# Attention scores moved to split float32r products, with the two components of a head on separate halves of the PE rows

A Trainium2 kernel in Tile, reviewed for correctness before it was run.

## The reference

~~~python
import math
import jax, jax.numpy as jnp
from jax import lax
import numpy as np
D_MODEL = 1024
BATCH = 1
SEQ = 512
DEPTH = 2
N_MIXERS = 2
N_ATTN_LAYERS = (DEPTH + 1) // 2
N_GMLP_LAYERS = DEPTH // 2
D_FF = 2816
DIFF_HEADS = 8
DIFF_HEAD_DIM = D_MODEL // DIFF_HEADS // 2
DIFF_V_DIM = 2 * DIFF_HEAD_DIM
DIFF_QK_WIDTH = DIFF_HEADS * 2 * DIFF_HEAD_DIM
DIFF_V_WIDTH = DIFF_HEADS * DIFF_V_DIM
Q_BLOCK = 128
GMLP_HALF = 2 * D_MODEL
GMLP_GROUPS = 8
GMLP_CHUNK = 128
RMS_EPS = 1e-6
LN_EPS = 1e-5
kernel_name = "hybrid_diffattn_chunked_sgu_macaron"
def _rmsnorm(x, g):
    xf = x.astype(jnp.float32)
    y = xf * lax.rsqrt(jnp.mean(xf * xf, axis=-1, keepdims=True) + RMS_EPS)
    return (y * g.astype(jnp.float32)).astype(x.dtype)
def _layernorm(x, g, b):
    xf = x.astype(jnp.float32)
    mu = jnp.mean(xf, axis=-1, keepdims=True)
    xc = xf - mu
    var = jnp.mean(xc * xc, axis=-1, keepdims=True)
    y = xc * lax.rsqrt(var + LN_EPS) * g.astype(jnp.float32) + b.astype(jnp.float32)
    return y.astype(x.dtype)
def _swiglu_ffn(x, w_gate_up, w_down):
    g, u = jnp.split(x @ w_gate_up, 2, axis=-1)
    return (jax.nn.silu(g) * u) @ w_down
def _lambda_init(layer_idx):
    return 0.8 - 0.6 * math.exp(-0.3 * layer_idx)
def _diff_attention(h, w_in, w_out, q_norm, k_norm, lq1, lk1, lq2, lk2, subln, lam_init):
    B, S, _ = h.shape
    H, d, dv = DIFF_HEADS, DIFF_HEAD_DIM, DIFF_V_DIM
    q, k, v = jnp.split(h @ w_in, [DIFF_QK_WIDTH, 2 * DIFF_QK_WIDTH], axis=-1)
    q = _rmsnorm(q.reshape(B, S, H, 2, d), q_norm) * (d ** -0.5)
    k = _rmsnorm(k.reshape(B, S, H, 2, d), k_norm)
    v = v.reshape(B, S, H, dv)
    lam = (jnp.exp(jnp.sum(lq1.astype(jnp.float32) * lk1.astype(jnp.float32)))
           - jnp.exp(jnp.sum(lq2.astype(jnp.float32) * lk2.astype(jnp.float32)))
           + lam_init)
    outs = []
    for i in range(S // Q_BLOCK):
        L = (i + 1) * Q_BLOCK
        q_blk = q[:, i * Q_BLOCK:L]
        s = jnp.einsum('bqhcd,bkhcd->bhcqk', q_blk, k[:, :L]).astype(jnp.float32)
        qpos = i * Q_BLOCK + jnp.arange(Q_BLOCK)
        kpos = jnp.arange(L)
        mask = kpos[None, :] <= qpos[:, None]
        p = jax.nn.softmax(jnp.where(mask, s, -jnp.inf), axis=-1)
        a = (p[:, :, 0] - lam * p[:, :, 1]).astype(v.dtype)
        outs.append(jnp.einsum('bhqk,bkhe->bqhe', a, v[:, :L]))
    o = jnp.concatenate(outs, axis=1)
    o = _rmsnorm(o, subln) * (1.0 - lam_init)
    return o.reshape(B, S, DIFF_V_WIDTH) @ w_out
def _chunked_sgu(h, w_in, b_in, ln_g, ln_b, w_s, b_s, w_out, b_out):
    B, S, _ = h.shape
    z = jax.nn.gelu(h @ w_in + b_in, approximate=False)
    u, v = jnp.split(z, 2, axis=-1)
    v = _layernorm(v, ln_g, ln_b)
    nc = S // GMLP_CHUNK
    gc = GMLP_HALF // GMLP_GROUPS
    v = v.reshape(B, nc, GMLP_CHUNK, GMLP_GROUPS, gc)
    causal = jnp.tril(jnp.ones((GMLP_CHUNK, GMLP_CHUNK), dtype=bool))
    w = jnp.where(causal, w_s, 0.0)
    s = jnp.einsum('gts,bnsgc->bntgc', w, v) + jnp.transpose(b_s)[None, None, :, :, None]
    gated = u * s.reshape(B, S, GMLP_HALF)
    return gated @ w_out + b_out
def setup_inputs(seed: int = 0) -> dict:
    key = jax.random.key(seed)
    ks = jax.random.split(key, 32)
    f32 = jnp.float32
    nrm = lambda k, shape, scale: jax.random.normal(k, shape, f32) * scale
    gain = lambda k, shape: 1.0 + 0.02 * jax.random.normal(k, shape, f32)
    NA, NG = N_ATTN_LAYERS, N_GMLP_LAYERS
    return {
        "x": jax.random.normal(ks[0], (BATCH, SEQ, D_MODEL), f32),
        "ffn1_norm": gain(ks[1], (DEPTH, D_MODEL)),
        "ffn1_w_gate_up": nrm(ks[2], (DEPTH, D_MODEL, 2 * D_FF), D_MODEL ** -0.5),
        "ffn1_w_down": nrm(ks[3], (DEPTH, D_FF, D_MODEL), D_FF ** -0.5),
        "mix_norm": gain(ks[4], (DEPTH, D_MODEL)),
        "ffn2_norm": gain(ks[5], (DEPTH, D_MODEL)),
        "ffn2_w_gate_up": nrm(ks[6], (DEPTH, D_MODEL, 2 * D_FF), D_MODEL ** -0.5),
        "ffn2_w_down": nrm(ks[7], (DEPTH, D_FF, D_MODEL), D_FF ** -0.5),
        "attn_w_in": nrm(ks[8], (NA, D_MODEL, 2 * DIFF_QK_WIDTH + DIFF_V_WIDTH), D_MODEL ** -0.5),
        "attn_w_out": nrm(ks[9], (NA, DIFF_V_WIDTH, D_MODEL), DIFF_V_WIDTH ** -0.5),
        "attn_q_norm": gain(ks[10], (NA, DIFF_HEAD_DIM)),
        "attn_k_norm": gain(ks[11], (NA, DIFF_HEAD_DIM)),
        "attn_lambda_q1": nrm(ks[12], (NA, DIFF_HEAD_DIM), 0.1),
        "attn_lambda_k1": nrm(ks[13], (NA, DIFF_HEAD_DIM), 0.1),
        "attn_lambda_q2": nrm(ks[14], (NA, DIFF_HEAD_DIM), 0.1),
        "attn_lambda_k2": nrm(ks[15], (NA, DIFF_HEAD_DIM), 0.1),
        "attn_subln": gain(ks[16], (NA, DIFF_V_DIM)),
        "gmlp_w_in": nrm(ks[17], (NG, D_MODEL, 2 * GMLP_HALF), D_MODEL ** -0.5),
        "gmlp_b_in": nrm(ks[18], (NG, 2 * GMLP_HALF), 0.02),
        "gmlp_ln_g": gain(ks[19], (NG, GMLP_HALF)),
        "gmlp_ln_b": nrm(ks[20], (NG, GMLP_HALF), 0.02),
        "gmlp_w_s": nrm(ks[21], (NG, GMLP_GROUPS, GMLP_CHUNK, GMLP_CHUNK), 0.5 * GMLP_CHUNK ** -0.5),
        "gmlp_b_s": gain(ks[22], (NG, GMLP_GROUPS, GMLP_CHUNK)),
        "gmlp_w_out": nrm(ks[23], (NG, GMLP_HALF, D_MODEL), GMLP_HALF ** -0.5),
        "gmlp_b_out": nrm(ks[24], (NG, D_MODEL), 0.02),
    }
def reference(x, ffn1_norm, ffn1_w_gate_up, ffn1_w_down, mix_norm, ffn2_norm, ffn2_w_gate_up,
              ffn2_w_down, attn_w_in, attn_w_out, attn_q_norm, attn_k_norm, attn_lambda_q1,
              attn_lambda_k1, attn_lambda_q2, attn_lambda_k2, attn_subln, gmlp_w_in, gmlp_b_in,
              gmlp_ln_g, gmlp_ln_b, gmlp_w_s, gmlp_b_s, gmlp_w_out, gmlp_b_out):
    for i in range(DEPTH):
        x = x + 0.5 * _swiglu_ffn(_rmsnorm(x, ffn1_norm[i]), ffn1_w_gate_up[i], ffn1_w_down[i])
        h = _rmsnorm(x, mix_norm[i])
        j = i // N_MIXERS
        if i % N_MIXERS == 0:
            x = x + _diff_attention(h, attn_w_in[j], attn_w_out[j], attn_q_norm[j], attn_k_norm[j],
                                    attn_lambda_q1[j], attn_lambda_k1[j], attn_lambda_q2[j],
                                    attn_lambda_k2[j], attn_subln[j], _lambda_init(i))
        else:
            x = x + _chunked_sgu(h, gmlp_w_in[j], gmlp_b_in[j], gmlp_ln_g[j], gmlp_ln_b[j],
                                 gmlp_w_s[j], gmlp_b_s[j], gmlp_w_out[j], gmlp_b_out[j])
        x = x + 0.5 * _swiglu_ffn(_rmsnorm(x, ffn2_norm[i]), ffn2_w_gate_up[i], ffn2_w_down[i])
    return x
_first_inputs = setup_inputs
def setup_inputs(seed=0):
    import zlib
    import numpy as np
    out = dict(_first_inputs(seed))
    spreads = {}
    factors = {'ffn1_norm': 4.045,
     'ffn2_norm': 6.298,
     'attn_q_norm': 3.806,
     'attn_k_norm': 4.125,
     'attn_lambda_q2': 8.0,
     'attn_subln': 13.327,
     'gmlp_b_in': 5.564,
     'gmlp_ln_g': 64.0,
     'gmlp_ln_b': 64.0,
     'gmlp_b_s': 52.304,
     'gmlp_b_out': 34.592}
    for name, (base, spread) in spreads.items():
        noise = np.random.default_rng([zlib.crc32(name.encode()), seed]).standard_normal(out[name].shape)
        drawn = base * np.exp(spread * noise) if base else spread * noise
        out[name] = __import__('jax').numpy.asarray(drawn.astype(out[name].dtype))
    for name, factor in factors.items():
        out[name] = (out[name] * factor).astype(out[name].dtype)
    return out
_narrow_inputs = setup_inputs
def setup_inputs(seed=0):
    out = dict(_narrow_inputs(seed))
    wider = {'gmlp_ln_g': 8.78, 'gmlp_ln_b': 8.38, 'gmlp_b_s': 3.73, 'gmlp_b_out': 3.74}
    for name, times in wider.items():
        mean = out[name].mean()
        out[name] = (mean + times * (out[name] - mean)).astype(out[name].dtype)
    return out
_drawn_inputs = setup_inputs
def setup_inputs(seed=0):
    import zlib
    import numpy as np
    out = dict(_drawn_inputs(seed))
    spreads = {}
    factors = {}
    for name, (base, spread) in spreads.items():
        noise = np.random.default_rng([zlib.crc32(name.encode()), seed]).standard_normal(out[name].shape)
        drawn = base * np.exp(spread * noise) if base else spread * noise
        out[name] = __import__('jax').numpy.asarray(drawn.astype(out[name].dtype))
    for name, factor in factors.items():
        out[name] = (out[name] * factor).astype(out[name].dtype)
    return out
~~~

## The kernel before

This version passed the check below.

~~~python
import math
from contextlib import ExitStack
import concourse.bass as bass
import concourse.tile as tile
from concourse import mybir
from concourse.masks import make_identity
from concourse._compat import with_exitstack
F32 = mybir.dt.float32
F32R = mybir.dt.float32r
BF16 = mybir.dt.bfloat16
I32 = mybir.dt.int32
AF = mybir.ActivationFunctionType
ALU = mybir.AluOpType
AX = mybir.AxisListType
P = 128
S = 512
NT = S // P
D = 1024
KT = D // P
FF = 2816
FT = FF // P
FH = FT // 2
H = 8
HD = 64
G = 8
RMS_EPS = 1e-6
LN_EPS = 1e-5
LAM_INIT = 0.8 - 0.6 * math.exp(-0.3 * 0)
MASK = -1e30
RSQRT_MAGIC = float(0x5F3759DF)
C_GAIN = 0
C_BOUT = 48
C_SUBLN = 56
C_QN = 57
C_KN = 58
C_BU = 59
C_LAM = 75
N_SMALL = C_LAM + 4 * HD
DOWN_CUT = 6
O_BUFS = 4
U_BUFS = 4
QK_BUFS = 5
BANKS = {"pp": 4, "ps": 3, "po": 1}
HOP = 0.2
END = "end"
@with_exitstack
def kernel_body(
    ctx: ExitStack,
    tc: tile.TileContext,
    xT: bass.AP,
    small: bass.AP,
    gate_up: bass.AP,
    down: bass.AP,
    w_qk: bass.AP,
    w_v: bass.AP,
    w_ao: bass.AP,
    w_gv: bass.AP,
    w_gu: bass.AP,
    w_go: bass.AP,
    w_s: bass.AP,
    b_s: bass.AP,
    b_in: bass.AP,
    ln_g: bass.AP,
    ln_b: bass.AP,
    out: bass.AP,
):
    nc = tc.nc
    const = ctx.enter_context(tc.tile_pool(name="const", bufs=1))
    acts = ctx.enter_context(tc.tile_pool(name="acts", bufs=1))
    wraw = ctx.enter_context(tc.tile_pool(name="wraw", bufs=2))
    wsplit = ctx.enter_context(tc.tile_pool(name="wsplit", bufs=5))
    stat = ctx.enter_context(tc.tile_pool(name="stat", bufs=2))
    psum = ctx.enter_context(tc.tile_pool(name="psum", bufs=8, space=bass.MemoryType.PSUM))
    def bank(name, tag="ps"):
        return psum.tile([P, 512], F32, tag=tag, name=name, bufs=BANKS[tag])
    sm = const.tile([P, N_SMALL], F32, name="sm")
    x = [acts.tile([P, S], F32, name=f"x{k}") for k in range(KT)]
    xh = [acts.tile([P, S], F32R, name=f"xh{k}") for k in range(KT)]
    xl = [acts.tile([P, S], F32R, name=f"xl{k}") for k in range(KT)]
    ident = const.tile([P, P], F32, name="ident")
    make_identity(nc, ident)
    ident_b = const.tile([P, P], BF16, name="ident_b")
    make_identity(nc, ident_b)
    mask_b = const.tile([P, P], BF16, name="mask_b")
    nc.gpsimd.memset(mask_b, 0.0)
    nc.gpsimd.affine_select(
        out=mask_b, in_=mask_b, compare_op=ALU.is_ge, fill=MASK, base=0,
        pattern=[[-1, P]], channel_multiplier=1,
    )
    ones = const.tile([P, P], F32, name="ones")
    nc.vector.memset(ones, 1.0)
    ones_r = const.tile([P, P], F32R, name="ones_r")
    nc.scalar.activation(ones_r, ones, AF.Copy)
    def f32(ap):
        return ap.bitcast(F32)
    def load(src, n, name):
        raw = wraw.tile([P, 2048], F32, tag="raw", name=name)
        nc.sync.dma_start(raw[:, :n], src)
        return raw
    def split(raw, lo, n, name):
        wh = wsplit.tile([P, 1024], F32R, tag="wh", name=name + "h")
        wl = wsplit.tile([P, 1024], F32R, tag="wl", name=name + "l")
        nc.scalar.activation(wh[:, :n], raw[:, lo:lo + n], AF.Copy)
        nc.vector.tensor_tensor(wl[:, :n], raw[:, lo:lo + n], f32(wh[:, :n]), op=ALU.subtract)
        return wh, wl
    def mm3(ps, sh, sl, mh, ml, start, stop):
        nc.tensor.matmul(ps, sh, mh, start=start, stop=False)
        nc.tensor.matmul(ps, sh, ml, start=False, stop=False)
        nc.tensor.matmul(ps, sl, mh, start=False, stop=stop)
    def rsqrt(v, n, name):
        y = stat.tile([P, n], F32, tag=f"rs_y{n}", name=name + "y")
        t = stat.tile([P, n], F32, tag=f"rs_t{n}", name=name + "t")
        nc.vector.tensor_scalar(
            y.bitcast(I32), v.bitcast(I32), -0.5, RSQRT_MAGIC, op0=ALU.mult, op1=ALU.add
        )
        for _ in range(3):
            nc.vector.tensor_tensor(t, y, y, op=ALU.mult)
            nc.vector.scalar_tensor_tensor(t, t, -0.5, v, op0=ALU.mult, op1=ALU.mult)
            nc.vector.scalar_tensor_tensor(y, t, 1.5, y, op0=ALU.add, op1=ALU.mult)
        return y
    class Norm:
        def __init__(self, layer, kind, name):
            self.g0 = C_GAIN + (layer * 3 + kind) * KT
            self.name = name
            self.acc = stat.tile([P, S], F32, tag="sqacc", name=name + "acc", bufs=1)
        def add(self, k):
            self.halves(k)
            self.square(k)
        def halves(self, k):
            g = sm[:, self.g0 + k:self.g0 + k + 1]
            nc.scalar.activation(xh[k], x[k], AF.Copy, scale=g)
            nc.vector.scalar_tensor_tensor(xl[k], x[k], g, f32(xh[k]), op0=ALU.mult, op1=ALU.subtract)
        def square(self, k):
            if k == 0:
                nc.scalar.activation(self.acc, x[k], AF.Square)
            else:
                sq = stat.tile([P, S], F32, tag="sq", name=f"{self.name}sq{k}")
                nc.scalar.activation(sq, x[k], AF.Square)
                nc.vector.tensor_tensor(self.acc, self.acc, sq, op=ALU.add)
        def rstd(self):
            ps = bank(self.name + "ss", "po")
            for n in range(NT):
                nc.tensor.matmul(
                    ps[:, n:n + 1], self.acc[:, n * P:(n + 1) * P], ones[:, 0:1], start=True, stop=True
                )
            v = stat.tile([P, NT], F32, tag="rs_v4", name=self.name + "v")
            nc.vector.tensor_scalar(v, ps[:, :NT], 1.0 / D, RMS_EPS, op0=ALU.mult, op1=ALU.add)
            return rsqrt(v, NT, self.name)
        def rows(self, r):
            rh = stat.tile([P, NT], F32R, tag="rh", name=self.name + "rh")
            rl = stat.tile([P, NT], F32, tag="rl", name=self.name + "rl")
            nc.vector.tensor_scalar(rh, r, 1.0, None, op0=ALU.mult)
            nc.vector.tensor_tensor(rl, r, f32(rh), op=ALU.subtract)
            ps = bank(self.name + "rb", "po")
            for part, half in ((f32(rh), "h"), (rl, "l")):
                dg = stat.tile([P, NT, P], F32R, tag="sq", name=f"{self.name}dg{half}")
                nc.vector.tensor_tensor(
                    dg,
                    ident.unsqueeze(1).broadcast_to([P, NT, P]),
                    part.unsqueeze(2).broadcast_to([P, NT, P]),
                    op=ALU.mult,
                )
                nc.tensor.matmul(
                    ps, ones_r, dg.rearrange("p a b -> p (a b)"), start=(half == "h"), stop=(half == "l")
                )
            rb = stat.tile([P, S], F32, tag="rb", name=self.name + "rbs", bufs=1)
            nc.scalar.activation(rb, ps, AF.Copy)
            return rb
    def begin(norm):
        raw = wraw.tile([P, 2048], F32, tag="raw", name="w0")
        cuts = [(0, 1), (1, 2), (2, 4), (4, 6), (6, 8)]
        for a, b in cuts:
            for k in range(a, b):
                nc.sync.dma_start(x[k], xT[k])
            nc.sync.dma_start(raw[:, a * 256:b * 256], gate_up[0, 0][:, a * 256:b * 256])
        nc.sync.dma_start(sm[:, C_BOUT:], small[:, C_BOUT:])
        parts = [
            [wsplit.tile([P, 1024], F32R, tag=t, name=f"w0{q}{t}") for t in ("wh", "wl")] for q in range(2)
        ]
        for a, b in cuts:
            wh, wl = parts[a // 4]
            src, dst = raw[:, a * 256:b * 256], slice(a % 4 * 256, (a % 4 + b - a) * 256)
            norm.halves(a)
            nc.scalar.activation(wh[:, dst], src, AF.Copy)
            nc.vector.tensor_tensor(wl[:, dst], src, f32(wh[:, dst]), op=ALU.subtract)
            for k in range(a + 1, b):
                norm.halves(k)
        for k in range(KT):
            norm.square(k)
        return parts
    def ffn(layer, which, norm, nxt):
        f = layer * 2 + which
        nm = f"f{f}"
        with ExitStack() as c:
            hp = c.enter_context(tc.tile_pool(name=nm + "h", bufs=1, reuse_waits="tile"))
            tp = c.enter_context(tc.tile_pool(name=nm + "t", bufs=2, reuse_waits="tile"))
            def gated(j, jj, ps):
                gt = tp.tile([P, S], F32, tag="gt", name=f"{nm}g{j}")
                nc.vector.tensor_tensor(gt, ps[0], rb, op=ALU.mult)
                nc.scalar.activation(gt, gt, AF.Silu)
                ut = tp.tile([P, S], F32, tag="ut", name=f"{nm}u{j}")
                nc.vector.tensor_tensor(ut, ps[1], rb, op=ALU.mult)
                nc.vector.tensor_tensor(ut, ut, gt, op=ALU.mult)
                a = hp.tile([P, S], F32R, tag=f"hh{jj}", name=f"{nm}hh{j}")
                b = hp.tile([P, S], F32R, tag=f"hl{jj}", name=f"{nm}hl{j}")
                nc.scalar.activation(a, ut, AF.Copy)
                nc.vector.tensor_tensor(b, ut, f32(a), op=ALU.subtract)
                hh.append(a)
                hl.append(b)
            first = which == 0 and layer == 0
            rb = None
            for half in range(2):
                hh, hl, late = [], [], []
                for jj in range(FH):
                    j = half * FH + jj
                    if first and j == 0:
                        parts = begin(norm)
                    else:
                        raw = load(gate_up[f, j], 2 * D, f"{nm}gu{j}")
                        parts = [split(raw, q * D, D, f"{nm}w{j}{q}") for q in range(2)]
                    ps = [bank(f"{nm}p{j}{u}", "ps" if first and j == 1 else "pp") for u in range(2)]
                    for k in range(KT):
                        wh, wl = parts[k // 4]
                        for u in range(2):
                            c0 = slice((k % 4 * 2 + u) * P, (k % 4 * 2 + u + 1) * P)
                            mm3(ps[u], wh[:, c0], wl[:, c0], xh[k], xl[k], k == 0, k == KT - 1)
                        if rb is None and jj == first:
                            if k == 3:
                                r = norm.rstd()
                            elif k == KT - 1:
                                rb = norm.rows(r)
                    late.append((j, jj, ps))
                    if rb is not None:
                        for unit in late:
                            gated(*unit)
                        late = []
                for m in range(KT):
                    raw = load(down[f, half, m], FH * P, f"{nm}d{half}{m}")
                    parts = [
                        split(raw, 0, DOWN_CUT * P, f"{nm}dw{half}{m}a"),
                        split(raw, DOWN_CUT * P, (FH - DOWN_CUT) * P, f"{nm}dw{half}{m}b"),
                    ]
                    pt = bank(f"{nm}dp{half}{m}", "pp")
                    for k in range(FH):
                        wh, wl = parts[k // DOWN_CUT]
                        c0 = slice((k % DOWN_CUT) * P, (k % DOWN_CUT + 1) * P)
                        mm3(pt, wh[:, c0], wl[:, c0], hh[k], hl[k], k == 0, k == FH - 1)
                    nc.vector.scalar_tensor_tensor(x[m], pt, 0.5, x[m], op0=ALU.mult, op1=ALU.add)
                    if half == 1:
                        if nxt is not None:
                            nxt.add(m)
                        else:
                            nc.sync.dma_start(out[m], x[m])
    class Weights:
        def __init__(self, srcs):
            self.srcs, self.raws, self.parts, self.ready = srcs, {}, {}, {}
        def fetch(self, i):
            if i < len(self.srcs) and i not in self.raws:
                self.raws[i] = load(self.srcs[i][1], 2048, f"{self.srcs[i][0]}r")
        def use(self, p):
            for q in range(p, p + 3):
                if q < 2 * len(self.srcs) and q not in self.parts:
                    self.fetch(q // 2)
                    self.parts[q] = split(self.raws[q // 2], q % 2 * 1024, 1024, f"{self.srcs[q // 2][0]}s{q % 2}")
                    self.ready[q] = yield 0, [("A", 0.95), ("D", 1.14)], False
            self.fetch((p + 2) // 2 + 1)
            yield 0, [], self.ready[p]
    def interleave(tasks):
        done, state, sent, now = {}, {}, {}, 0.0
        clock = {"A": 0.0, "D": 0.0}
        todo = list(tasks)
        while todo:
            best, first = None, None
            for task in todo:
                name, after, gen = task
                if any(d.lstrip("<") not in done for d in after):
                    continue
                at = max([state.get(name, 0.0)] + [done[d] for d in after if d[0] != "<"])
                if at <= now:
                    best = task
                    break
                if first is None or at < first:
                    first = at
            if best is None:
                now = first
                continue
            name, after, gen = best
            try:
                products, chain, wait = gen.send(sent.get(name))
            except StopIteration:
                done[name] = max(now, state.get(name, 0.0))
                todo.remove(best)
                continue
            now += products
            t = now
            for e, d in chain:
                t = max(t + HOP, clock[e]) + d
                clock[e] = t
            sent[name] = t
            if wait == END:
                done[name] = t + HOP
                todo.remove(best)
            else:
                state[name] = t + HOP if wait is True else max(now, wait or 0.0)
    def project(weights, p, nm, norm, rr, taken):
        ps = [bank(f"{nm}p{n}", "pp") for n in range(NT)]
        def products(k, n):
            wh, wl = weights.parts[p + k // 2]
            c0, t0 = slice(k % 2 * 512, (k % 2 + 1) * 512), slice(n * P, (n + 1) * P)
            mm3(ps[n], xh[k][:, t0], xl[k][:, t0], wh[:, c0], wl[:, c0], k == 0, k == KT - 1)
        for k in range(KT - 2):
            if k % 2 == 0:
                yield from weights.use(p + k // 2)
            for n in range(NT):
                products(k, n)
                if n % 2 == 1:
                    yield 1.3, [], False
        if not rr:
            rr["r"] = norm.rstd()
        yield from weights.use(p + 3)
        for n in range(NT):
            products(KT - 2, n)
            products(KT - 1, n)
            yield 1.3, taken(n, ps[n]), False
    def attention(norm, nxt):
        with ExitStack() as c:
            a2 = c.enter_context(tc.tile_pool(name="a2", bufs=2, reuse_waits="tile"))
            kg = const.tile([P, 1], F32, name="kg")
            nc.vector.tensor_scalar(
                kg, sm[:, C_KN:C_KN + 1], sm[:, C_QN:C_QN + 1], HD ** -0.5, op0=ALU.mult, op1=ALU.mult
            )
            sg = const.tile([P, 1], F32, name="sg")
            nc.vector.tensor_scalar(sg, sm[:, C_SUBLN:C_SUBLN + 1], 1.0 - LAM_INIT, None, op0=ALU.mult)
            lq = sm[:, C_LAM:C_LAM + 4 * HD].rearrange("p (a b d) -> p a b d", a=2, b=2)
            lp = const.tile([P, 2, HD], F32, name="lp")
            nc.vector.tensor_tensor(lp, lq[:, :, 0, :], lq[:, :, 1, :], op=ALU.mult)
            ls = const.tile([P, 2], F32, name="ls")
            nc.vector.reduce_sum(ls, lp, axis=AX.X)
            nc.scalar.activation(ls, ls, AF.Exp)
            nlam = const.tile([P, 1], F32, name="nlam")
            nc.vector.tensor_tensor(nlam, ls[:, 1:2], ls[:, 0:1], op=ALU.subtract)
            nc.vector.tensor_scalar(nlam, nlam, -LAM_INIT, None, op0=ALU.add)
            order = [("qk", 0), ("v", 0), ("qk", 1), ("qk", 2), ("qk", 3), ("v", 1)] + [("w", hp) for hp in range(4)]
            srcs, where = [], {}
            for w, i in order:
                where[w, i] = 2 * len(srcs)
                if w == "w":
                    srcs.append((f"aw{i}", w_ao[i]))
                else:
                    srcs += [(f"a{w}{i}{t}", (w_qk if w == "qk" else w_v)[i, t]) for t in range(2)]
            weights = Weights(srcs)
            rr = {}
            qks, ssqs, kts, rqs, vts, ocs, sms, es, ats, ons, outs = {}, {}, {}, {}, {}, {}, {}, {}, {}, {}, {}
            def qk_block(hp):
                nm = f"qk{hp}"
                ssqs[hp] = stat.tile([P, NT, 8], F32, tag="ssq", name=nm + "ssq")
                def taken(n, ps):
                    sq = stat.tile([P, S], F32, tag="sq", name=f"{nm}sq{n}")
                    nc.scalar.activation(sq, ps, AF.Square)
                    qks[hp, n] = a2.tile([P, 512], F32, tag="qk", name=f"{nm}n{n}", bufs=QK_BUFS)
                    nc.scalar.activation(qks[hp, n], ps, AF.Copy)
                    nc.vector.reduce_sum(ssqs[hp][:, n, :], sq.rearrange("p (g d) -> p g d", d=HD), axis=AX.X)
                    return [("A", 1.0), ("D", 0.6)]
                yield from project(weights, where["qk", hp], nm, norm, rr, taken)
            def v_block(b):
                vts[b] = a2.tile([P, NT, 512], F32, tag="vt", name=f"vt{b}", bufs=2)
                def taken(n, ps):
                    nc.scalar.activation(vts[b][:, n, :], ps, AF.Copy, scale=rr["r"][:, n:n + 1])
                    return [("A", 0.6)]
                yield from project(weights, where["v", b], f"v{b}", norm, rr, taken)
            def qk_norm(hp):
                nm = f"qk{hp}"
                if "r2" not in rr:
                    r2 = rr["r2"] = const.tile([P, NT], F32, name="r2")
                    nc.vector.tensor_tensor(r2, rr["r"], rr["r"], op=ALU.mult)
                    nc.vector.tensor_scalar(r2, r2, 1.0 / HD, None, op0=ALU.mult)
                rs = stat.tile([P, NT, 8], F32, tag="rsv", name=nm + "rsv")
                nc.vector.tensor_tensor(
                    rs, ssqs[hp], rr["r2"].unsqueeze(2).broadcast_to([P, NT, 8]), op=ALU.mult
                )
                rsf = rs.rearrange("p a b -> p (a b)")
                nc.vector.tensor_scalar(rsf, rsf, RMS_EPS, None, op0=ALU.add)
                y = rsqrt(rsf, NT * 8, nm)
                rq = rqs[hp] = a2.tile([P, NT, 8], F32, tag="rq", name=nm + "rq", bufs=3)
                nc.vector.tensor_tensor(
                    rq, y.rearrange("p (a b) -> p a b", b=8),
                    rr["r"].unsqueeze(2).broadcast_to([P, NT, 8]), op=ALU.mult,
                )
                yield 0, [("D", 2.8)], True
                for n in range(NT):
                    kk = qks[hp, n][:, 256:512].rearrange("p (g d) -> p g d", d=HD)
                    nc.vector.tensor_tensor(
                        kk, kk, rq[:, n, 4:8].unsqueeze(2).broadcast_to([P, 4, HD]), op=ALU.mult
                    )
                yield 0, [("D", 1.3)], END
            def qk_turn(hp):
                nm = f"qk{hp}"
                kts[hp] = {}
                for j in (0, 2, 1, 3):
                    pt = bank(f"{nm}t{j}")
                    for n in range(NT):
                        nc.tensor.transpose(pt[:, n * P:(n + 1) * P], qks[hp, n][:, j * P:(j + 1) * P], ident)
                    st = a2.tile([P, S], F32, tag=f"qkT{j}", name=f"{nm}T{j}", bufs=2)
                    if j < 2:
                        nc.scalar.activation(st, pt, AF.Copy)
                    else:
                        nc.scalar.activation(st, pt, AF.Copy, scale=kg)
                    kts[hp][j] = st
                    yield 0.44, [("A", 0.57)], END if j == 3 else False
            def scores(h, i):
                hp, hh, nm = h // 2, h % 2, f"a{h}"
                qT, kT, rq = kts[hp][hh], kts[hp][2 + hh], rqs[hp]
                if i == 0:
                    sms[h] = stat.tile([P, 2, NT], F32, tag="sums", name=nm + "sums", bufs=4)
                sums = sms[h]
                L = (i + 1) * P
                ee = []
                for cc in range(2):
                    c0 = slice(cc * HD, (cc + 1) * HD)
                    ps = bank(f"{nm}s{i}{cc}")
                    nc.tensor.matmul(ps[:, :L], qT[c0, i * P:L], kT[c0, :L], start=True, stop=False)
                    nc.tensor.matmul(ps[:, i * P:L], ident_b, mask_b, start=False, stop=True)
                    mx = stat.tile([P, 2], F32, tag="mx", name=f"{nm}m{i}{cc}", bufs=8)
                    nc.vector.reduce_max(mx[:, 0:1], ps[:, :L], axis=AX.X)
                    sc = rq[:, i, hh * 2 + cc:hh * 2 + cc + 1]
                    nc.vector.tensor_scalar(mx[:, 1:2], mx[:, 0:1], sc, -1.0, op0=ALU.mult, op1=ALU.mult)
                    e = a2.tile([P, L], F32, tag=f"e{cc}{i}", name=f"{nm}e{i}{cc}", bufs=2 - cc)
                    nc.scalar.activation(
                        e, ps[:, :L], AF.Exp, bias=mx[:, 1:2], scale=sc, accum_out=sums[:, cc, i:i + 1]
                    )
                    ee.append(e)
                cf = stat.tile([P, 1], F32, tag="cf", name=f"{nm}cf{i}", bufs=8)
                nc.vector.reciprocal(cf, sums[:, 1, i:i + 1])
                nc.vector.tensor_scalar(cf, cf, sums[:, 0, i:i + 1], nlam, op0=ALU.mult, op1=ALU.mult)
                nc.vector.scalar_tensor_tensor(ee[0], ee[1], cf, ee[0], op0=ALU.mult, op1=ALU.add)
                es[h, i] = ee[0]
                yield (
                    0.44 * (i + 1) + 0.12,
                    [("D", 0.7 + 0.27 * i), ("A", 0.86 + 0.22 * i), ("D", 0.4), ("D", 0.25 + 0.13 * i)], END,
                )
            def turn(h, i):
                nm, L = f"a{h}", (i + 1) * P
                e = es.pop((h, i))
                pt = bank(f"{nm}at{i}")
                for j in range(i + 1):
                    nc.tensor.transpose(pt[:, j * P:(j + 1) * P], e[:, j * P:(j + 1) * P], ident)
                at = a2.tile([P, L], F32, tag=f"at{i}", name=f"{nm}atT{i}", bufs=1)
                nc.scalar.activation(at, pt[:, :L], AF.Copy)
                ats[h, i] = at
                yield 0.11 * (i + 1), [("A", 0.25 + 0.09 * i)], END
            def values(h, i):
                at = ats.pop((h, i))
                if i == 0:
                    ocs[h] = bank(f"a{h}o", "po")
                for j in range(i + 1):
                    nc.tensor.matmul(
                        ocs[h][:, i * P:(i + 1) * P], at[:, j * P:(j + 1) * P],
                        vts[h // 4][:, j, h % 4 * P:(h % 4 + 1) * P],
                        start=(j == 0), stop=(j == i),
                    )
                yield 0.22 * (i + 1), [], END
            def head_norm(h):
                nm, sums = f"a{h}", sms.pop(h)
                oc = a2.tile([P, S], F32, tag="on", name=nm + "on", bufs=2)
                nc.scalar.activation(oc, ocs.pop(h), AF.Copy)
                sq = stat.tile([P, S], F32, tag="sq", name=nm + "sq")
                nc.scalar.activation(sq, oc, AF.Square)
                ss = stat.tile([P, NT], F32, tag="oss", name=nm + "ss")
                nc.vector.reduce_sum(ss, sq.rearrange("p (n e) -> p n e", e=P), axis=AX.X)
                yield 0, [("A", 1.0), ("D", 0.6)], True
                r0 = stat.tile([P, NT], F32, tag="or0", name=nm + "r0")
                nc.vector.reciprocal(r0, sums[:, 0, :])
                v = stat.tile([P, NT], F32, tag="ov", name=nm + "v")
                nc.vector.tensor_tensor(v, ss, r0, op=ALU.mult)
                nc.vector.tensor_tensor(v, v, r0, op=ALU.mult)
                nc.vector.tensor_scalar(v, v, 1.0 / P, RMS_EPS, op0=ALU.mult, op1=ALU.add)
                y = rsqrt(v, NT, nm)
                nc.vector.tensor_tensor(y, y, r0, op=ALU.mult)
                on = oc.rearrange("p (n e) -> p n e", e=P)
                nc.vector.tensor_tensor(on, on, y.unsqueeze(2).broadcast_to([P, NT, P]), op=ALU.mult)
                ons[h] = on
                yield 0, [("D", 3.4)], END
            def head_turn(h):
                nm, on = f"a{h}", ons.pop(h)
                pt = bank(nm + "ot")
                for n in range(NT):
                    nc.tensor.transpose(pt[:, n * P:(n + 1) * P], on[:, n, :], ident)
                oh = a2.tile([P, S], F32R, tag="oh", name=nm + "oh", bufs=O_BUFS)
                ol = a2.tile([P, S], F32R, tag="ol", name=nm + "ol", bufs=O_BUFS)
                nc.scalar.activation(oh, pt, AF.Copy, scale=sg)
                nc.vector.scalar_tensor_tensor(ol, pt, sg, f32(oh), op0=ALU.mult, op1=ALU.subtract)
                outs[h] = (oh, ol)
                yield 0.44, [("A", 0.57), ("D", 0.66)], END
            def out_part(hp):
                last = order[-1] == ("w", hp)
                for m in range(KT):
                    p = where["w", hp] + m // 4
                    if m % 4 == 0:
                        yield from weights.use(p)
                    wh, wl = weights.parts[p]
                    pt = bank(f"aop{hp}{m}", "pp")
                    for k in range(2):
                        c0 = slice((m % 4 * 2 + k) * P, (m % 4 * 2 + k + 1) * P)
                        oh, ol = outs[hp * 2 + k]
                        mm3(pt, wh[:, c0], wl[:, c0], oh, ol, k == 0, k == 1)
                    nc.vector.tensor_tensor(x[m], pt, x[m], op=ALU.add)
                    if last:
                        nxt.add(m)
                        yield 1.3, [("D", 0.6), ("A", 1.1), ("D", 1.3)], False
                    else:
                        yield 1.3, [("D", 0.6)], False
            tasks = []
            for hp in range(4):
                after = [f"z{hp}"] + ([f"<s{h}.3" for h in (2 * hp - 4, 2 * hp - 3)] if hp >= 2 else [])
                tasks.append((f"t{hp}", after, qk_turn(hp)))
                tasks.append((f"z{hp}", [f"qk{hp}"], qk_norm(hp)))
                for h in (2 * hp, 2 * hp + 1):
                    for i in range(NT):
                        q = h * NT + i
                        at = lambda d: [f"{(q - d) // NT}.{(q - d) % NT}"] if q >= d else []
                        tasks.append((f"p{h}.{i}", [f"e{h}.{i}", f"v{h // 4}"] + [f"<p{t}" for t in at(1)]
                                      + ([f"<n{h - 1}"] if h >= 1 else []), values(h, i)))
                        tasks.append((f"e{h}.{i}", [f"s{h}.{i}"] + [f"<p{t}" for t in at(NT)]
                                      + [f"<e{t}" for t in at(1)], turn(h, i)))
                        tasks.append((f"s{h}.{i}", [f"t{hp}"] + [f"<e{t}" for t in at(2 * NT)]
                                      + [f"<s{t}" for t in at(1)], scores(h, i)))
                    tasks.append((f"n{h}", [f"p{h}.3"], head_norm(h)))
                    tasks.append((f"o{h}", [f"n{h}"] + ([f"w{(h - O_BUFS) // 2}"] if h >= O_BUFS else []),
                                  head_turn(h)))
            prev = []
            for w, i in order:
                if w == "w":
                    tasks.append((f"w{i}", [f"o{2 * i}", f"o{2 * i + 1}"] + prev, out_part(i)))
                else:
                    tasks.append((f"{w}{i}", prev, qk_block(i) if w == "qk" else v_block(i)))
                prev = [f"{w}{i}"]
            interleave(tasks)
    def gmlp(norm, nxt):
        with ExitStack() as c:
            ap = c.enter_context(tc.tile_pool(name="gp", bufs=1, reuse_waits="tile"))
            a2 = c.enter_context(tc.tile_pool(name="g2", bufs=2, reuse_waits="tile"))
            wT = ap.tile([P, G, P], F32, name="wT")
            nc.sync.dma_start(wT, w_s)
            nc.gpsimd.affine_select(
                out=wT, in_=wT, compare_op=ALU.is_ge, fill=0.0, base=0,
                pattern=[[0, G], [1, P]], channel_multiplier=-1,
            )
            bs = ap.tile([P, G, P], F32, name="bs")
            nc.sync.dma_start(bs, b_s.unsqueeze(0).broadcast_to([P, G, P]))
            v32 = [ap.tile([P, 2 * D], F32, name=f"gv{n}") for n in range(NT)]
            st = ap.tile([P, NT, 4, 6], F32, name="lnst")
            mv = ap.tile([P, NT, 2], F32, name="lnmv")
            order = [("v", b) for b in range(4)] + [("u", c) for c in range(8)]
            order += [("w", 0)] + [("u", c) for c in range(8, 12)] + [("w", 1)]
            order += [("u", c) for c in range(12, 16)] + [("w", 2), ("w", 3)]
            srcs, where, pieces = [], {}, 0
            for w, b in order:
                where[w, b] = pieces
                if w == "u":
                    pieces += 1
                    if b % 2 == 0:
                        srcs.append((f"gu{b}", w_gu[b // 2]))
                else:
                    pieces += 4
                    srcs += [(f"g{w}{b}{t}", (w_gv if w == "v" else w_go)[b, t]) for t in range(2)]
            weights = Weights(srcs)
            rr, us, gts = {}, {}, {}
            def row(src, b, tag):
                t = a2.tile([P, 512], F32, tag=tag, name=f"{tag}{b}", bufs=1)
                nc.sync.dma_start(t, src[:, b * 512:(b + 1) * 512].broadcast_to([P, 512]))
                return t
            def v_block(b):
                br = row(b_in, 4 + b, "bin")
                def taken(n, ps):
                    z = v32[n][:, b * 512:(b + 1) * 512]
                    nc.vector.scalar_tensor_tensor(z, ps, rr["r"][:, n:n + 1], br, op0=ALU.mult, op1=ALU.add)
                    nc.scalar.activation(z, z, AF.Gelu)
                    nc.vector.bn_stats(st[:, n, b, :], z)
                    return [("D", 0.66), ("A", 0.5), ("D", 0.6)]
                yield from project(weights, where["v", b], f"gv{b}", norm, rr, taken)
            def u_tile(c):
                if "rb" not in rr:
                    rr["rb"] = norm.rows(rr["r"])
                yield from weights.use(where["u", c])
                wh, wl = weights.parts[where["u", c]]
                ps = bank(f"gup{c}", "pp")
                for k in range(KT):
                    c0 = slice(k * P, (k + 1) * P)
                    mm3(ps, wh[:, c0], wl[:, c0], xh[k], xl[k], k == 0, k == KT - 1)
                    if k % 2 == 1 and k < KT - 1:
                        yield 1.3, [], False
                ut = us[c] = a2.tile([P, S], F32, tag="gut", name=f"gut{c}", bufs=U_BUFS)
                nc.vector.tensor_tensor(ut, ps, rr["rb"], op=ALU.mult)
                nc.scalar.activation(ut, ut, AF.Gelu, bias=sm[:, C_BU + c:C_BU + c + 1])
                yield 1.3, [("D", 0.6), ("A", 0.6)], END
            def layer_norm():
                for n in range(NT):
                    nc.vector.bn_aggr(mv[:, n, :], st[:, n].rearrange("p a b -> p (a b)"))
                v = stat.tile([P, NT], F32, tag="rs_v4", name="lnv")
                nc.vector.tensor_scalar(v, mv[:, :, 1], LN_EPS, None, op0=ALU.add)
                rr["y"] = rsqrt(v, NT, "ln")
                yield 0, [("D", 4.0)], END
            def affine(b):
                gr, lr = row(ln_g, b, "lng"), row(ln_b, b, "lnb")
                for n in range(NT):
                    vv = v32[n][:, b * 512:(b + 1) * 512]
                    nc.vector.scalar_tensor_tensor(vv, vv, mv[:, n, 0:1], gr, op0=ALU.subtract, op1=ALU.mult)
                    nc.vector.scalar_tensor_tensor(vv, vv, rr["y"][:, n:n + 1], lr, op0=ALU.mult, op1=ALU.add)
                    yield 0, [("D", 1.3)], END if n == NT - 1 else True
            def mix(c):
                b, j, g = c // 4, c % 4, c // 2
                if j == 0:
                    gts[b] = (
                        a2.tile([P, 4, S], F32R, tag="gh", name=f"gh{b}"),
                        a2.tile([P, 4, S], F32R, tag="gl", name=f"gl{b}"),
                    )
                gh, gl = (t[:, j, :] for t in gts[b])
                ps = bank(f"gs{c}")
                for n in range(NT):
                    nc.tensor.matmul(
                        ps[:, n * P:(n + 1) * P], v32[n][:, c * P:(c + 1) * P], wT[:, g, :], start=True, stop=True
                    )
                ut = us.pop(c)
                t = a2.tile([P, S], F32, tag="gst", name=f"gst{c}", bufs=1)
                nc.vector.tensor_tensor(
                    t.rearrange("p (n t) -> p n t", t=P), ps.rearrange("p (n t) -> p n t", t=P),
                    bs[:, g, :].unsqueeze(1).broadcast_to([P, NT, P]), op=ALU.add,
                )
                nc.vector.tensor_tensor(ut, ut, t, op=ALU.mult)
                nc.scalar.activation(gh, ut, AF.Copy)
                nc.vector.tensor_tensor(gl, ut, f32(gh), op=ALU.subtract)
                yield 0.87, [("D", 1.2), ("A", 0.5), ("D", 0.6)], END
            def out_part(b):
                gh, gl = gts[b]
                for m in range(KT):
                    p = where["w", b] + m // 2
                    if m % 2 == 0:
                        yield from weights.use(p)
                    wh, wl = weights.parts[p]
                    pt = bank(f"gop{b}{m}", "pp")
                    for k in range(4):
                        c0 = slice((m % 2 * 4 + k) * P, (m % 2 * 4 + k + 1) * P)
                        mm3(pt, wh[:, c0], wl[:, c0], gh[:, k, :], gl[:, k, :], k == 0, k == 3)
                    if b == 0:
                        nc.vector.scalar_tensor_tensor(
                            x[m], pt, sm[:, C_BOUT + m:C_BOUT + m + 1], x[m], op0=ALU.add, op1=ALU.add
                        )
                    else:
                        nc.vector.tensor_tensor(x[m], pt, x[m], op=ALU.add)
                    if b == 3:
                        nxt.add(m)
                        yield 2.6, [("D", 0.6), ("A", 1.1), ("D", 1.3)], False
                    else:
                        yield 2.6, [("D", 0.6)], False
            tasks = []
            for c in range(16):
                b = c // 4
                tasks.append((f"m{c}", [f"u{c}", f"f{b}"] + ([f"w{b - 2}"] if b >= 2 else []), mix(c)))
                if c % 4 == 3:
                    tasks.append((f"f{b}", ["ln"] + ([f"<m{4 * b - 1}"] if b else []), affine(b)))
            tasks.append(("ln", ["v3"], layer_norm()))
            prev = []
            for w, b in order:
                after = [f"m{c}" for c in range(4 * b, 4 * b + 4)] if w == "w" else []
                if w == "u" and b >= U_BUFS:
                    after = [f"<m{b - U_BUFS}"]
                tasks.append((f"{w}{b}", prev + after, {"v": v_block, "u": u_tile, "w": out_part}[w](b)))
                prev = [f"<{w}{b}"]
            interleave(tasks)
    nc.sync.dma_start(sm[:, :C_BOUT], small[:, :C_BOUT])
    n0 = Norm(0, 0, "n0")
    n1 = Norm(0, 1, "n1")
    ffn(0, 0, n0, n1)
    n2 = Norm(0, 2, "n2")
    attention(n1, n2)
    n3 = Norm(1, 0, "n3")
    ffn(0, 1, n2, n3)
    n4 = Norm(1, 1, "n4")
    ffn(1, 0, n3, n4)
    n5 = Norm(1, 2, "n5")
    gmlp(n4, n5)
    ffn(1, 1, n5, None)
def _layout(i):
    import numpy as np
    f = {k: np.asarray(v) for k, v in i.items()}
    a = {}
    a["xT"] = f["x"][0].T.reshape(KT, P, S)
    gains = np.stack([f["ffn1_norm"], f["mix_norm"], f["ffn2_norm"]], 1)
    cols = [gains.reshape(6 * KT, P).T, f["gmlp_b_out"][0].reshape(KT, P).T, f["attn_subln"][0][:, None]]
    for n in ("attn_q_norm", "attn_k_norm"):
        cols.append(np.concatenate([f[n][0], f[n][0]])[:, None])
    cols.append(f["gmlp_b_in"][0, :2 * D].reshape(16, P).T)
    lam = np.concatenate([f["attn_lambda_" + n][0] for n in ("q1", "k1", "q2", "k2")])
    cols.append(np.broadcast_to(lam, (P, 4 * HD)))
    a["small"] = np.concatenate(cols, 1)
    gu = np.stack([f["ffn1_w_gate_up"], f["ffn2_w_gate_up"]], 1).reshape(4, KT, P, 2, FT, P)
    a["gate_up"] = gu.transpose(0, 4, 2, 1, 3, 5).reshape(4, FT, P, 2 * D)
    dn = np.stack([f["ffn1_w_down"], f["ffn2_w_down"]], 1).reshape(4, 2, FH, P, KT, P)
    a["down"] = dn.transpose(0, 1, 4, 3, 2, 5).reshape(4, 2, KT, P, FH * P)
    def moving(w):
        k, n = w.shape
        w = w.reshape(2, 4, P, n // 512, 512)
        return w.transpose(3, 0, 2, 1, 4).reshape(n // 512, 2, P, 2048)
    w = f["attn_w_in"][0]
    qk = np.stack([w[:, :D].reshape(D, 4, 256), w[:, D:2 * D].reshape(D, 4, 256)], 2)
    a["w_qk"] = moving(qk.reshape(D, 2 * D))
    a["w_v"] = moving(w[:, 2 * D:])
    wo = f["attn_w_out"][0].reshape(4, 2, P, KT, P)
    a["w_ao"] = wo.transpose(0, 2, 3, 1, 4).reshape(4, P, 2048)
    w = f["gmlp_w_in"][0]
    a["w_gv"] = moving(w[:, 2 * D:])
    a["w_gu"] = w[:, :2 * D].reshape(KT, P, 4, 2, 2, P).transpose(2, 3, 1, 4, 0, 5).reshape(8, P, 2048)
    wg = f["gmlp_w_out"][0].reshape(4, 4, P, 2, 4, P)
    a["w_go"] = wg.transpose(0, 3, 2, 4, 1, 5).reshape(4, 2, P, 2048)
    a["w_s"] = f["gmlp_w_s"][0].transpose(2, 0, 1)
    a["b_s"] = f["gmlp_b_s"][0]
    a["b_in"] = f["gmlp_b_in"]
    a["ln_g"] = f["gmlp_ln_g"]
    a["ln_b"] = f["gmlp_ln_b"]
    return {k: np.ascontiguousarray(v) for k, v in a.items()}
_INS = [
    "xT", "small", "gate_up", "down", "w_qk", "w_v", "w_ao", "w_gv", "w_gu", "w_go", "w_s", "b_s",
    "b_in", "ln_g", "ln_b",
]
def kernel(**inputs):
    import numpy as np
    import concourse.bacc as _bacc
    import concourse.tile as _tile
    from concourse import mybir as _mybir
    from concourse.bass_utils import run_bass_kernel_spmd as _run
    laid = _layout(inputs)
    nc = _bacc.Bacc("TRN2", target_bir_lowering=False, num_devices=1)
    arrays, args = {}, []
    for name in _INS:
        a = laid[name]
        arrays[f"in_{name}_dram"] = a
        args.append(nc.dram_tensor(f"in_{name}_dram", a.shape, _mybir.dt.from_np(a.dtype), kind="ExternalInput").ap())
    args.append(nc.dram_tensor("out_dram", (KT, P, S), F32, kind="ExternalOutput").ap())
    with _tile.TileContext(nc) as tc:
        kernel_body(tc, *args)
    r = _run(nc, [arrays], core_ids=[0])
    got = r.results[0]["out_dram"]
    return np.ascontiguousarray(got.reshape(D, S).T)[None]
~~~

## The change

The change replaces the plain fp32 score matmuls by the three-product float32r scheme that the projections already use. Each transposed q and k tile is kept as a rounded high part and a residual low part. The two components of a differential head occupy partitions 0–63 and 64–127, so their products are issued alternately into two PSUM banks and can overlap on the PE array. The causal mask matmul is cut into two 64-row halves to suit this row tiling, and the scheduler's cost estimate for `scores` is lowered.

~~~diff
--- before.py
+++ after.py
@@ -399,28 +399,42 @@
                 for j in (0, 2, 1, 3):
                     pt = bank(f"{nm}t{j}")
                     for n in range(NT):
                         nc.tensor.transpose(pt[:, n * P:(n + 1) * P], qks[hp, n][:, j * P:(j + 1) * P], ident)
-                    st = a2.tile([P, S], F32, tag=f"qkT{j}", name=f"{nm}T{j}", bufs=2)
+                    th = a2.tile([P, S], F32R, tag=f"qkTh{j}", name=f"{nm}Th{j}", bufs=2)
+                    tl = a2.tile([P, S], F32R, tag=f"qkTl{j}", name=f"{nm}Tl{j}", bufs=2)
                     if j < 2:
-                        nc.scalar.activation(st, pt, AF.Copy)
+                        nc.scalar.activation(th, pt, AF.Copy)
+                        nc.vector.tensor_tensor(tl, pt, f32(th), op=ALU.subtract)
                     else:
-                        nc.scalar.activation(st, pt, AF.Copy, scale=kg)
-                    kts[hp][j] = st
-                    yield 0.44, [("A", 0.57)], END if j == 3 else False
+                        nc.scalar.activation(th, pt, AF.Copy, scale=kg)
+                        nc.vector.scalar_tensor_tensor(tl, pt, kg, f32(th), op0=ALU.mult, op1=ALU.subtract)
+                    kts[hp][j] = (th, tl)
+                    yield 0.44, [("A", 0.57), ("D", 0.69)], END if j == 3 else False
             def scores(h, i):
                 hp, hh, nm = h // 2, h % 2, f"a{h}"
                 qT, kT, rq = kts[hp][hh], kts[hp][2 + hh], rqs[hp]
                 if i == 0:
                     sms[h] = stat.tile([P, 2, NT], F32, tag="sums", name=nm + "sums", bufs=4)
                 sums = sms[h]
                 L = (i + 1) * P
                 ee = []
+                pss = [bank(f"{nm}s{i}{cc}") for cc in range(2)]
+                rows = [slice(cc * HD, (cc + 1) * HD) for cc in range(2)]
+                for a, b in ((0, 0), (0, 1), (1, 0)):
+                    for cc in range(2):
+                        c0 = rows[cc]
+                        nc.tensor.matmul(
+                            pss[cc][:, :L], qT[a][c0, i * P:L], kT[b][c0, :L], start=(a + b == 0), stop=False
+                        )
+                for half in range(2):
+                    for cc in range(2):
+                        c0 = rows[cc ^ half]
+                        nc.tensor.matmul(
+                            pss[cc][:, i * P:L], ident_b[c0, :], mask_b[c0, :], start=False, stop=(half == 1)
+                        )
                 for cc in range(2):
-                    c0 = slice(cc * HD, (cc + 1) * HD)
-                    ps = bank(f"{nm}s{i}{cc}")
-                    nc.tensor.matmul(ps[:, :L], qT[c0, i * P:L], kT[c0, :L], start=True, stop=False)
-                    nc.tensor.matmul(ps[:, i * P:L], ident_b, mask_b, start=False, stop=True)
+                    ps = pss[cc]
                     mx = stat.tile([P, 2], F32, tag="mx", name=f"{nm}m{i}{cc}", bufs=8)
                     nc.vector.reduce_max(mx[:, 0:1], ps[:, :L], axis=AX.X)
                     sc = rq[:, i, hh * 2 + cc:hh * 2 + cc + 1]
                     nc.vector.tensor_scalar(mx[:, 1:2], mx[:, 0:1], sc, -1.0, op0=ALU.mult, op1=ALU.mult)
@@ -434,9 +448,9 @@
                 nc.vector.tensor_scalar(cf, cf, sums[:, 0, i:i + 1], nlam, op0=ALU.mult, op1=ALU.mult)
                 nc.vector.scalar_tensor_tensor(ee[0], ee[1], cf, ee[0], op0=ALU.mult, op1=ALU.add)
                 es[h, i] = ee[0]
                 yield (
-                    0.44 * (i + 1) + 0.12,
+                    0.17 * (i + 1) + 0.16,
                     [("D", 0.7 + 0.27 * i), ("A", 0.86 + 0.22 * i), ("D", 0.4), ("D", 0.25 + 0.13 * i)], END,
                 )
             def turn(h, i):
                 nm, L = f"a{h}", (i + 1) * P
~~~

## The check

The check is the build for the chip, then a run in the instruction-level simulator with its race detector on. The run must end, and the outputs must be finite and agree with the reference within bounds. The ways it can end:

A. it passes
B. a data race: two accesses to the same memory (SBUF, PSUM or DRAM) that nothing orders, a PSUM bank conflict among them
C. a semaphore race: a wait that different increments can meet, or an increment or clear that is not ordered with a wait and can change what the wait sees
D. deadlock or hang: instructions wait on each other for ever, whether the build finds the cycle, the simulator stops, or the run times out
E. NaN or inf turns up in an output or on the way
F. wrong values: finite, but they differ from the reference by more than the check allows
G. a read of memory that was never written or still holds another tile's data, or an access out of bounds
H. the build refuses the kernel: no space, an operand or instruction that the hardware rules do not allow, or a check of the builder such as low-precision accumulation
I. the chip stops the program with an error

## The review, before the run

**SBUF space (least trusted).** The old code kept one tile per `j`, tag `qkT{j}`, `bufs=2`: 4 × 2 × 2048 = 16,384 bytes per partition. The new code has `qkTh{j}` and `qkTl{j}`, both `[P, S]` F32R with `bufs=2`, so 32,768 bytes. No other buffer shrinks.

Bytes per partition during attention:
- `const`: `sm` 1,344, identities, mask, ones, `lp` and small scalars, about 4,060.
- `acts`: 24 tiles of 2,048 = 49,152.
- `wraw`: 2 × 8,192 = 16,384.
- `wsplit`: `wh` and `wl`, 5 × 4,096 each = 40,960.
- `stat`: `sqacc` 2,048, `sq` 4,096, `rb` 2,048, the rest about 2,200, so about 10,370.
- `a2`: `qk` 10,240; `vt` 16,384; `rq` 384; `qkTh`/`qkTl` 32,768; `e0*` 10,240; `e1*` 5,120; `at*` 5,120; `on` 4,096; `oh`/`ol` 16,384. Sum 100,736.

The total is about 221,660 bytes, or 216.5 KiB. The Trainium skill's "SBUF — State Buffer" page gives 224 KiB active on trn2, of which about 208 KiB (212,992 bytes) remains after the descriptor scratch. The overrun is about 8.5 KiB, far more than padding could explain.

Before the change the same sum was about 205,280 bytes, which fits. `gmlp` adds 41,376 and 49,152 bytes to a base of about 120,930, giving about 211,460 bytes. That is only 1.5 KiB under 208 KiB, and the single-buffered `gst`, `lng`, `lnb` and `bin` look like a fit to that limit. The FFN and attention pools are never open together, since each sits in its own `ExitStack`, but `acts`, `wraw`, `wsplit` and `stat` stay open throughout. The change fits only if the scratch is not reserved.

**PSUM banks and row tiles.** `pss` takes two of the three `ps` banks at once. Both are released by this unit's own `reduce_max` and `exp`, neither of which needs another `ps` bank. The third bank remains for `turn`, `qk_turn` and `head_turn`. No cycle of slots appears.

The skill's "PSUM — Partial Sum Buffer" page forbids simultaneous writes from different row tiles to one bank. The order is (bank 0, rows 0–63), (bank 1, rows 64–127), repeated. The second mask pass swaps the rows via `rows[cc ^ half]`. (bank 0, upper rows) must follow (bank 1, upper rows) on the same row group, and by then the earlier, equally long (bank 0, lower rows) matmul has streamed. This leaves a small doubt only.

**Accumulation.** `start=(a + b == 0)` is true only for the first product of each bank, over all `:L` columns, so every later write adds. The last mask half has `stop=True` over `i * P:L` only, as the old mask matmul did.

**Mask.** `ident_b[c0, :].T @ mask_b[c0, :]` summed over both halves equals the full mask. The zero products with -1e30 are finite.

**Split.** For k, `tl` is `pt * kg - th`, with `th` the rounded `pt * kg`. For q, it is `pt - th`. Only one tensor input is in PSUM, and `head_turn` already uses the same form.

**Operands.** Both score operands are F32R, with 64 partitions starting at 0 or 64, M = 128 and N ≤ 512. Start partition 64 was already used in fp32. F32R with K = 64 is new here, which is a smaller build risk.

**Reuse.** `t{hp}` still waits for `<s{2hp-4}.3` and `<s{2hp-3}.3`, so the two buffers of each `qkTh`/`qkTl` tag rotate in emission order. The lower product estimate changes emission order only within the `after` constraints. Semaphores are generated, with none written by hand.

**Numerics.** Only the low × low term is dropped, as in `mm3`. No uninitialised read was found: both tiles are fully written before use, and `ps[:, :L]` is fully written.

Chances: A 0.16, B 0.03, C 0.01, D 0.02, E 0.01, F 0.02, G 0.01, H 0.73, I 0.01.

Forecast: H

## The result

The version was refused by the build.

~~~text
ValueError: Not enough space for pool "a2" with 98.375 kb per partition, max_allocated=0 in MemoryType.SB. There was 89.75 kb per partition left
  Pool allocated at kernel.py:327
  line 754, in kernel: kernel_body(tc, *args)
~~~

## The repair

A later version passed the same check. Against the failing version:

~~~diff
--- before.py
+++ after.py
@@ -400,8 +400,8 @@
                     pt = bank(f"{nm}t{j}")
                     for n in range(NT):
                         nc.tensor.transpose(pt[:, n * P:(n + 1) * P], qks[hp, n][:, j * P:(j + 1) * P], ident)
-                    th = a2.tile([P, S], F32R, tag=f"qkTh{j}", name=f"{nm}Th{j}", bufs=2)
-                    tl = a2.tile([P, S], F32R, tag=f"qkTl{j}", name=f"{nm}Tl{j}", bufs=2)
+                    th = a2.tile([P, S], F32R, tag="qk"[j // 2] + "Th", name=f"{nm}Th{j}", bufs=3)
+                    tl = a2.tile([P, S], F32R, tag="qk"[j // 2] + "Tl", name=f"{nm}Tl{j}", bufs=3)
                     if j < 2:
                         nc.scalar.activation(th, pt, AF.Copy)
                         nc.vector.tensor_tensor(tl, pt, f32(th), op=ALU.subtract)
@@ -426,19 +426,18 @@
                         nc.tensor.matmul(
                             pss[cc][:, :L], qT[a][c0, i * P:L], kT[b][c0, :L], start=(a + b == 0), stop=False
                         )
-                for half in range(2):
-                    for cc in range(2):
-                        c0 = rows[cc ^ half]
-                        nc.tensor.matmul(
-                            pss[cc][:, i * P:L], ident_b[c0, :], mask_b[c0, :], start=False, stop=(half == 1)
-                        )
+                for cc in range(2):
+                    nc.tensor.matmul(pss[cc][:, i * P:L], ident_b, mask_b, start=False, stop=True)
                 for cc in range(2):
                     ps = pss[cc]
                     mx = stat.tile([P, 2], F32, tag="mx", name=f"{nm}m{i}{cc}", bufs=8)
                     nc.vector.reduce_max(mx[:, 0:1], ps[:, :L], axis=AX.X)
                     sc = rq[:, i, hh * 2 + cc:hh * 2 + cc + 1]
                     nc.vector.tensor_scalar(mx[:, 1:2], mx[:, 0:1], sc, -1.0, op0=ALU.mult, op1=ALU.mult)
-                    e = a2.tile([P, L], F32, tag=f"e{cc}{i}", name=f"{nm}e{i}{cc}", bufs=2 - cc)
+                    if cc == 0:
+                        e = a2.tile([P, L], F32, tag=f"e{i}", name=f"{nm}e{i}{cc}", bufs=2)
+                    else:
+                        e = a2.tile([P, S], F32, tag="e", name=f"{nm}e{i}{cc}", bufs=2)[:, :L]
                     nc.scalar.activation(
                         e, ps[:, :L], AF.Exp, bias=mx[:, 1:2], scale=sc, accum_out=sums[:, cc, i:i + 1]
                     )
~~~

## Which parts matter

Each of these was run through the same check:

- only the part of the repair at lines 403 to 404 (from `th = a2.tile([P, S], F32R, tag=f"qkTh{j}", name=f"{nm}Th{j}", bufs=2)`) of the failing version: was refused by the build, as before
- only the part of the repair at lines 429 to 434 (from `for half in range(2):`) of the failing version: was refused by the build, as before
- only the part of the repair at lines 441 to 441 (from `e = a2.tile([P, L], F32, tag=f"e{cc}{i}", name=f"{nm}e{i}{cc}", bufs=2`) of the failing version: was refused by the build, as before
- the repair without its part at lines 403 to 404 (from `th = a2.tile([P, S], F32R, tag=f"qkTh{j}", name=f"{nm}Th{j}", bufs=2)`) of the failing version: was refused by the build, as before
- the repair without its part at lines 429 to 434 (from `for half in range(2):`) of the failing version: failed with a data race ("PsumBankConflict: PSUM bank conflict (core 0): PE WRITE(a0s00_2839) and the earlier PE WRITE(a0s00_2839) both use PSUM bank 4, partitions 0-31, and nothing orders them: the earlier instruction is PE instruction #1768 and engine PE is only synchronized with PE instructions through #1738. PSUM collision: two Tensor Engine matmuls from different row tiles (stationary operands at SBUF partitions 0 and 64, tiling mode 64x128) write the same PSUM bank quadrant (partitions 0-127 and 0-127) without ordering. The PE array runs different row tiles of one tiling mo")
- the repair without its part at lines 441 to 441 (from `e = a2.tile([P, L], F32, tag=f"e{cc}{i}", name=f"{nm}e{i}{cc}", bufs=2`) of the failing version: was refused by the build, as before

## Why

The build refuses the kernel because the attention pool `a2` no longer fits in SBUF. The cause is the replacement of `qkT{j}` by two tiles, `tag=f"qkTh{j}"` and `tag=f"qkTl{j}"`, each `[P, S]` at 4 bytes with `bufs=2`.

One slot is 512 × 4 = 2,048 bytes per partition. The old form held 4 tags × 2 slots, or 16 KiB. The new form holds 8 tags × 2 slots, or 32 KiB. Nothing else in `a2` shrank.

The whole pool, in bytes per partition, is:
- `qk` 10,240 and `vt` 16,384
- `rq` 384
- `qkTh`/`qkTl` 32,768
- `e0*` 10,240, `e1*` 5,120 and `at*` 5,120
- `on` 4,096
- `oh`/`ol` 16,384

The sum is 100,736 bytes, exactly the 98.375 kb in the message. The pools opened earlier leave 89.75 kb, so the overrun is 8.625 KiB. With the old tiles `a2` came to 82.375 KiB, which fits in the same space.

Two parts of the repair remove the refusal, and both are needed:
- **The tile tags.** `tag="qk"[j // 2] + "Th"` makes `j` 0 and 1 share one tag and `j` 2 and 3 another, with `bufs=3`. That is 4 tags × 3 slots = 24 KiB, a saving of 8 KiB. `a2` would be 90.375 KiB, still 0.625 KiB too large. The run of this part alone was refused.
- **The second exponential.** The four `e1{i}` tags, one slot each, took 5 KiB. The single tag `"e"`, sized `[P, S]` with `bufs=2`, takes 4 KiB. The saving is 1 KiB, which leaves 97.375 KiB when it is the only change. That run was refused too.

Together they give 89.375 KiB, with 0.375 KiB to spare. The repair without either one was refused. This is a real cure, since the pool now needs less memory than is left.

The mask part (`for half in range(2):`) has nothing to do with the refusal. Alone it left the refusal unchanged.

It cures a second fault that the refusal hid. With the space repaired and the split mask kept, the run failed with `PsumBankConflict` on `a0s00_2839`, the bank of head 0, `i` = 0, `cc` = 0. All score products of that bank, and its first mask half, have their stationary operand at partition 0. Only the second mask half, with `rows[cc ^ half]` at `half` = 1, starts at partition 64. The two row tiles write the same bank and nothing orders them.

The repair goes back to one full 128-row `ident_b`, `mask_b` product per bank, so within one `scores` unit no bank is written from two different 64-row tiles. With it the whole repair passed.

The evidence does not settle whether a different saving of at least 8.625 KiB would do as well (not run). Nor does it show what the reduced rotation of slots costs in time.

## On a chip

The space fault cannot reach a chip, because the build stops with no program; this rests on the tool message. The hidden mask fault could do harm: the PSUM page of the Trainium skill says that unordered writes from different row tiles of one tiling mode to one bank and quadrant raise an error (status 1004) at four or more fp32 columns, and give silently wrong sums at one or two. These mask products are each 128 columns wide.

## The review in hindsight

The forecast was right. The step that decided it was the per-tag sum of `a2`: 100,736 bytes equals the tool's 98.375 kb exactly, and the estimated overrun of about 8.5 KiB is close to the true 8.625 KiB. The check that the old version and `gmlp` both fitted the same limit was consistent with it, but showed only that the limit is not lower; that the scratch is reserved came from the skill page.

There is one real flaw, in the PSUM paragraph. It says that "by then the earlier, equally long (bank 0, lower rows) matmul has streamed" and leaves only "a small doubt". That takes expected timing for ordering. The run with the space repaired and the split mask kept shows a bank conflict at this place.

The code showed it beforehand. For `cc` = 0 every score product uses `rows[0]`, while `rows[cc ^ half]` at `half` = 1 is `rows[1]`. So one bank is written from both row tiles, and all these writes are on PE with other matmuls but no wait between them. The review had quoted the rule and set it aside. The first failure did not change, because the build stops before the simulator runs.

## What to carry to other kernels

When a change doubles a buffer, for instance by keeping a high and a low part, sum the whole pool per partition, tag by tag times `bufs`, and compare it with what the pools opened earlier leave. One saving may not be enough: here 8 KiB and 1 KiB were both needed against an overrun of 8.625 KiB. When matmuls are put on row tiles, check whether any PSUM bank is written from two different row tiles of one tiling mode and, if so, what orders those writes, since expected streaming time is not an order. A refusal by the build can hide a second fault behind it.
